# FFN hidden-activation path: most chunks move from weight-stationary blocks to token-major matmuls, with a 16-bit-plane DMA transpose replacing the TensorE transposes

A Trainium2 kernel in Tile, reviewed for correctness before it was run.

## The reference

~~~python
import math
import jax, jax.numpy as jnp
from jax import lax
import numpy as np
D_MODEL = 1024
BATCH = 1
SEQ = 256
DEPTH = 2
CHUNK = 64
Q_BLOCK = 128
ROPE_THETA = 10000.0
RMS_EPS = 1e-6
D_FF = 2816
DA_HEADS = 4
DA_HEAD_DIM = 64
DA_V_DIM = 2 * DA_HEAD_DIM
DA_WIDTH = DA_HEADS * DA_V_DIM
ML_HEADS = 4
ML_QK_DIM = 64
ML_V_DIM = 128
ML_WIDTH = ML_HEADS * ML_V_DIM
ML_CONV = 4
ML_QK_COLS = 2 * ML_HEADS * ML_QK_DIM
MIX_WIDTH = DA_WIDTH + ML_WIDTH
COLS = (DA_HEADS * 2 * DA_HEAD_DIM, DA_HEADS * 2 * DA_HEAD_DIM, DA_WIDTH,
        ML_QK_COLS, ML_WIDTH, ML_WIDTH, 2 * ML_HEADS)
SPLIT_IDX = tuple(int(s) for s in np.cumsum(COLS)[:-1])
IN_COLS = int(sum(COLS))
kernel_name = 'hybrid_diffattn_mlstm_macaron'
def _rmsnorm(x, g):
    xf = x.astype(jnp.float32)
    y = xf * lax.rsqrt(jnp.mean(xf * xf, axis=-1, keepdims=True) + RMS_EPS)
    return (y * g.astype(jnp.float32)).astype(x.dtype)
def _swiglu(h, w_in, w_out):
    gate, up = jnp.split(h @ w_in, 2, axis=-1)
    return (jax.nn.silu(gate) * up) @ w_out
def _rope(t, seq_len):
    d = t.shape[-1]
    inv_freq = ROPE_THETA ** (-jnp.arange(0, d, 2, dtype=jnp.float32) / d)
    ang = jnp.arange(seq_len, dtype=jnp.float32)[:, None] * inv_freq[None, :]
    cos, sin = jnp.cos(ang), jnp.sin(ang)
    t1, t2 = t[..., : d // 2], t[..., d // 2:]
    return jnp.concatenate([t1 * cos - t2 * sin, t2 * cos + t1 * sin], axis=-1)
def _diff_attention(q, k, v, lam_vecs, subln_g, lam_init):
    B, S, _ = q.shape
    q = q.reshape(B, S, DA_HEADS, 2, DA_HEAD_DIM).transpose(0, 2, 3, 1, 4)
    k = k.reshape(B, S, DA_HEADS, 2, DA_HEAD_DIM).transpose(0, 2, 3, 1, 4)
    v = v.reshape(B, S, DA_HEADS, DA_V_DIM).transpose(0, 2, 1, 3)
    q = _rope(q, S) * (DA_HEAD_DIM ** -0.5)
    k = _rope(k, S)
    lam = (jnp.exp(jnp.sum(lam_vecs[0] * lam_vecs[1]))
           - jnp.exp(jnp.sum(lam_vecs[2] * lam_vecs[3])) + lam_init)
    n_blk = S // Q_BLOCK
    q_blocks = q.reshape(B, DA_HEADS, 2, n_blk, Q_BLOCK, DA_HEAD_DIM).transpose(3, 0, 1, 2, 4, 5)
    key_chunk = jnp.arange(S) // CHUNK
    def block(args):
        q_blk, blk = args
        s = jnp.einsum('bhcqd,bhckd->bhcqk', q_blk, k)
        q_chunk = (blk * Q_BLOCK + jnp.arange(Q_BLOCK)) // CHUNK
        mask = key_chunk[None, :] <= q_chunk[:, None]
        p = jax.nn.softmax(jnp.where(mask, s, -jnp.inf), axis=-1)
        a = p[:, :, 0] - lam * p[:, :, 1]
        return jnp.einsum('bhqk,bhkd->bhqd', a, v)
    o = lax.map(block, (q_blocks, jnp.arange(n_blk)))
    o = o.transpose(1, 0, 3, 2, 4).reshape(B, S, DA_HEADS, DA_V_DIM)
    o = _rmsnorm(o, subln_g) * (1.0 - lam_init)
    return o.reshape(B, S, DA_WIDTH)
def _causal_conv(t, w, b):
    S = t.shape[1]
    tp = jnp.pad(t, ((0, 0), (ML_CONV - 1, 0), (0, 0)))
    y = b
    for j in range(ML_CONV):
        y = y + w[j] * tp[:, j:j + S]
    return y
def _mlstm(qk, v, o, gates, conv_w, conv_b, gate_b, norm_g):
    B, S, _ = v.shape
    NC = S // CHUNK
    qk = jax.nn.silu(_causal_conv(qk, conv_w, conv_b))
    q, k = jnp.split(qk, 2, axis=-1)
    def chunks(t, d):
        return t.reshape(B, NC, CHUNK, ML_HEADS, d).transpose(0, 3, 1, 2, 4)
    q = chunks(q, ML_QK_DIM) * (ML_QK_DIM ** -0.5)
    k = chunks(k, ML_QK_DIM)
    v = chunks(v, ML_V_DIM)
    g = (gates + gate_b).reshape(B, NC, CHUNK, 2, ML_HEADS).transpose(3, 0, 4, 1, 2)
    log_i = g[0]
    log_f = jax.nn.log_sigmoid(g[1])
    b = jnp.cumsum(log_f, axis=-1)
    b_last = b[..., -1]
    a = b_last[..., None] - b + log_i
    def step(carry, xs):
        C, n, m = carry
        k_c, v_c, a_c, bl = xs
        m_new = jnp.maximum(bl + m, a_c.max(-1))
        w = jnp.exp(a_c - m_new[..., None])
        decay = jnp.exp(bl + m - m_new)
        C_new = decay[..., None, None] * C + jnp.einsum('bhl,bhle,bhld->bhed', w, v_c, k_c)
        n_new = decay[..., None] * n + jnp.einsum('bhl,bhld->bhd', w, k_c)
        return (C_new, n_new, m_new), (C, n, m)
    init = (jnp.zeros((B, ML_HEADS, ML_V_DIM, ML_QK_DIM), jnp.float32),
            jnp.zeros((B, ML_HEADS, ML_QK_DIM), jnp.float32),
            jnp.zeros((B, ML_HEADS), jnp.float32))
    xs = (k.transpose(2, 0, 1, 3, 4), v.transpose(2, 0, 1, 3, 4),
          a.transpose(2, 0, 1, 3), b_last.transpose(2, 0, 1))
    _, (C_prev, n_prev, m_prev) = lax.scan(step, init, xs)
    C_prev = C_prev.transpose(1, 2, 0, 3, 4)
    n_prev = n_prev.transpose(1, 2, 0, 3)
    m_prev = m_prev.transpose(1, 2, 0)
    causal = jnp.tril(jnp.ones((CHUNK, CHUNK), dtype=bool))
    D = jnp.where(causal, b[..., :, None] - b[..., None, :] + log_i[..., None, :], -jnp.inf)
    m_inter = b + m_prev[..., None]
    m = jnp.maximum(m_inter, D.max(-1))
    w = jnp.exp(D - m[..., None]) * jnp.einsum('bhcjd,bhcsd->bhcjs', q, k)
    decay = jnp.exp(m_inter - m)
    num = (jnp.einsum('bhcjs,bhcse->bhcje', w, v)
           + decay[..., None] * jnp.einsum('bhcjd,bhced->bhcje', q, C_prev))
    den = w.sum(-1) + decay * jnp.einsum('bhcjd,bhcd->bhcj', q, n_prev)
    h = num / jnp.maximum(jnp.abs(den), jnp.exp(-m))[..., None]
    h = h.transpose(0, 2, 3, 1, 4).reshape(B, S, ML_HEADS, ML_V_DIM)
    h = _rmsnorm(h, norm_g).reshape(B, S, ML_WIDTH)
    return jax.nn.sigmoid(o) * h
def _mixer(h, w_in, w_out, lam_vecs, subln_g, lam_init, conv_w, conv_b, gate_b, ml_norm_g):
    proj = (h @ w_in).astype(jnp.float32)
    da_q, da_k, da_v, ml_qk, ml_v, ml_o, ml_g = jnp.split(proj, SPLIT_IDX, axis=-1)
    y_da = _diff_attention(da_q, da_k, da_v, lam_vecs, subln_g, lam_init)
    y_ml = _mlstm(ml_qk, ml_v, ml_o, ml_g, conv_w, conv_b, gate_b, ml_norm_g)
    y = jnp.concatenate([y_da, y_ml], axis=-1).astype(h.dtype)
    return y @ w_out
def setup_inputs(seed: int = 0) -> dict:
    key = jax.random.key(seed)
    ks = jax.random.split(key, 13)
    f32 = jnp.float32
    x = jax.random.normal(ks[0], (BATCH, SEQ, D_MODEL), f32)
    ffn_w_in = jax.random.normal(ks[1], (DEPTH, 2, D_MODEL, 2 * D_FF), f32) * D_MODEL ** -0.5
    ffn_w_out = jax.random.normal(ks[2], (DEPTH, 2, D_FF, D_MODEL), f32) * D_FF ** -0.5
    norm_gains = 1.0 + 0.05 * jax.random.normal(ks[3], (DEPTH, 6, D_MODEL), f32)
    mix_w_in = jax.random.normal(ks[4], (DEPTH, D_MODEL, IN_COLS), f32) * D_MODEL ** -0.5
    mix_w_out = jax.random.normal(ks[5], (DEPTH, MIX_WIDTH, D_MODEL), f32) * MIX_WIDTH ** -0.5
    da_lambda = 0.1 * jax.random.normal(ks[6], (DEPTH, 4, DA_HEAD_DIM), f32)
    da_subln_g = 1.0 + 0.05 * jax.random.normal(ks[7], (DEPTH, DA_V_DIM), f32)
    ml_conv_w = jax.random.normal(ks[8], (DEPTH, ML_CONV, ML_QK_COLS), f32) * ML_CONV ** -0.5
    ml_conv_b = 0.01 * jax.random.normal(ks[9], (DEPTH, ML_QK_COLS), f32)
    ml_gate_b = jnp.concatenate([
        0.1 * jax.random.normal(ks[10], (DEPTH, ML_HEADS), f32),
        jax.random.uniform(ks[11], (DEPTH, ML_HEADS), f32, minval=3.0, maxval=6.0)], axis=-1)
    ml_norm_g = 1.0 + 0.05 * jax.random.normal(ks[12], (DEPTH, ML_V_DIM), f32)
    return {'x': x, 'ffn_w_in': ffn_w_in, 'ffn_w_out': ffn_w_out, 'norm_gains': norm_gains,
            'mix_w_in': mix_w_in, 'mix_w_out': mix_w_out, 'da_lambda': da_lambda,
            'da_subln_g': da_subln_g, 'ml_conv_w': ml_conv_w, 'ml_conv_b': ml_conv_b,
            'ml_gate_b': ml_gate_b, 'ml_norm_g': ml_norm_g}
def reference(x, ffn_w_in, ffn_w_out, norm_gains, mix_w_in, mix_w_out, da_lambda,
              da_subln_g, ml_conv_w, ml_conv_b, ml_gate_b, ml_norm_g):
    for l in range(DEPTH):
        g = norm_gains[l]
        h = _swiglu(_rmsnorm(x, g[0]), ffn_w_in[l, 0], ffn_w_out[l, 0])
        x = x + 0.5 * _rmsnorm(h, g[1])
        lam_init = 0.8 - 0.6 * math.exp(-0.3 * l)
        h = _mixer(_rmsnorm(x, g[2]), mix_w_in[l], mix_w_out[l], da_lambda[l], da_subln_g[l],
                   lam_init, ml_conv_w[l], ml_conv_b[l], ml_gate_b[l], ml_norm_g[l])
        x = x + _rmsnorm(h, g[3])
        h = _swiglu(_rmsnorm(x, g[4]), ffn_w_in[l, 1], ffn_w_out[l, 1])
        x = x + 0.5 * _rmsnorm(h, g[5])
    return x
_drawn_inputs = setup_inputs
def setup_inputs(seed=0):
    import zlib
    import numpy as np
    out = dict(_drawn_inputs(seed))
    spreads = {}
    factors = {'ml_conv_b': 7.249}
    for name, (base, spread) in spreads.items():
        noise = np.random.default_rng([zlib.crc32(name.encode()), seed]).standard_normal(out[name].shape)
        drawn = base * np.exp(spread * noise) if base else spread * noise
        out[name] = __import__('jax').numpy.asarray(drawn.astype(out[name].dtype))
    for name, factor in factors.items():
        out[name] = (out[name] * factor).astype(out[name].dtype)
    return out
~~~

## The kernel before

This version passed the check below.

Parts that the change does not touch are left out, as marked.

~~~python
import contextlib
import math
import numpy as np
import concourse.bass as bass
from concourse import mybir
F32 = mybir.dt.float32
F32R = mybir.dt.float32r
AF = mybir.ActivationFunctionType
ALU = mybir.AluOpType
AX = mybir.AxisListType
PSUM = bass.MemoryType.PSUM
P = 128
D = 1024
S = 256
NT = S // P
L = 2
DFF = 2816
NC_FF = DFF // 256
KT = D // P
CH = P
EPS = 1e-6
BIG = -1.0e30
DEFER = 3
TURN = 2
AHEAD = 2
AT = (0, 2, 6, 6, 7, 22, 24, 24, 24, 24, 36, 40, 24, 46, 34, 50, 43, 52, 52, 57, 61, 60, 61, 67, 67, 69, 71, 78, 74, 74, 78, 84)
FIRST = """W6 V3 T000 T001 A000 A001 B000 B001 W1 V1 T002 T003 H00 L00 A002 A003 B002 B003 W1 V1 M000 H01 L01
    T100 T101 T102 T103 M001 H02 L02 A100 A101 B100 B101 A102 A103 B102 B103 M002 H03 L03
    T010 T011 T012 T013 M100 A010 A011 B010 B011 A012 A013 B012 B013 T110 T111 T112 T113 M101 M102 M003 M103
    H10 L10 A110 A111 B110 B111 H11 L11 A112 A113 B112 B113 M010 M110 M011 M111 H12 L12 M012 M112 H13 L13 M013 M113"""
SCRATCH = 1024
FILL = 896
CFILL = 384
PIECES_FFN = 3 * NC_FF
MIX_GROUPS = (1536, 0, 512, 2048, 1024, 2560)
PIECES_MIX = 2 * len(MIX_GROUPS) + 4
PIECES_LAYER = 2 * PIECES_FFN + PIECES_MIX
C1 = (("wg", (L, KT, 8)), ("rope", (2, NT, 64)), ("convw", (L, 4, 4)), ("convb", (L, 4)),
      ("gda", (L,)), ("gml", (L,)), ("gateb", (L, 8)))
def _lam_init(l):
    return 0.8 - 0.6 * math.exp(-0.3 * l)
def _pack(inp):
    f32 = np.float32
    x = np.asarray(inp["x"])
    w_in, w_out = np.asarray(inp["ffn_w_in"]), np.asarray(inp["ffn_w_out"])
    m_in, m_out = np.asarray(inp["mix_w_in"]), np.asarray(inp["mix_w_out"])
    g = np.asarray(inp["norm_gains"])
    w = np.empty((L * PIECES_LAYER, P, 2048), f32)
    def ffn(at, l, f):
        a = w_in[l, f].reshape(2, 4, P, 2, NC_FF, 256)
        a = a.transpose(4, 0, 2, 1, 3, 5).reshape(NC_FF, 2, P, 2048)
        b = w_out[l, f].reshape(NC_FF, 2, P, D).transpose(0, 2, 1, 3).reshape(NC_FF, P, 2048)
        order = [a[0, 0], a[0, 1]]
        for c in range(1, NC_FF):
            order += [a[c, 0], a[c, 1], b[c - 1]]
        for piece in order + [b[NC_FF - 1]]:
            w[at] = piece
            at += 1
    for l in range(L):
# ... lines 60 to 62 left out
        for n, lo in enumerate(MIX_GROUPS):
            a = m_in[l][:, lo:lo + 512].reshape(2, 4, P, 512).transpose(0, 2, 1, 3)
            w[at + 2 * n:at + 2 * n + 2] = a.reshape(2, P, 2048)
        at += 2 * len(MIX_GROUPS)
        w[at:at + 4] = m_out[l].reshape(4, 2, P, D).transpose(0, 2, 1, 3).reshape(4, P, 2048)
        ffn(at + 4, l, 1)
# ... lines 69 to 79 left out
    inv = (f32(10000.0) ** (-np.arange(0, 64, 2, dtype=f32) / f32(64))).astype(f32)
    ang = np.arange(S, dtype=f32)[:, None] * inv[None, :]
    cos, sin = np.cos(ang).astype(f32), np.sin(ang).astype(f32)
    rope = np.stack([np.concatenate([cos, cos], 1), np.concatenate([-sin, sin], 1)])
    s = np.arange(P)[:, None]
    j = np.arange(P)[None, :]
    mask = np.where((s // CH == j // CH) & (s <= j), 0.0, BIG).astype(f32)
    first = (np.arange(S) % CH == 0)
# ... lines 88 to 90 left out
    parts = {
        "wg": m_in[:, :, 3072:3080].reshape(L, KT, P, 8).transpose(2, 0, 1, 3),
        "rope": rope.reshape(2, NT, P, 64).transpose(2, 0, 1, 3),
        "convw": np.asarray(inp["ml_conv_w"]).reshape(L, 4, 4, P).transpose(3, 0, 2, 1),
        "convb": np.asarray(inp["ml_conv_b"]).reshape(L, 4, P).transpose(2, 0, 1),
        "gda": np.asarray(inp["da_subln_g"]).T,
        "gml": np.asarray(inp["ml_norm_g"]).T,
        "gateb": everywhere(inp["ml_gate_b"]),
    }
    arrays["c1"] = np.concatenate([parts[n].reshape(P, -1) for n, _ in C1], 1)
    arrays["mask"] = mask
    arrays["scan"] = np.ascontiguousarray(np.broadcast_to(scan.reshape(1, 512), (100, 512)))
    return arrays
class _Trunk:
    def __init__(self, tc, a, out, pools):
        self.tc, self.nc, self.a, self.out = tc, tc.nc, a, out
        self.const, self.wr, self.wl, self.wh, self.tr, self.k2, self.k4, self.ded, self.hp, self.sm, self.ps = pools
        self.piece_at = 0
        self.n = 0
        self.turns = []
        self.halves = 0
        self.both = [None, None]
        self.lend = True
    def name(self, s):
        self.n += 1
        return f"{s}_{self.n}"
    TAGS = {"kwn": ("kwn", 1), "aT0": ("aT0", 1), "aT1": ("aT1", 1)}
    for _n in ("nat", "ra", "rb", "rv", "tmp", "y", "so", "xg"):
        TAGS[_n] = ("ev", 5)
    def t2(self, nm, shape=(P, 512), dt=F32):
        tag, bufs = self.TAGS.get(nm, ("k2", 4))
        return self.k2.tile(list(shape), dt, tag=tag, bufs=bufs, name=self.name(nm))
    def t4(self, nm, shape):
        return self.k4.tile(list(shape), F32, tag="k4", name=self.name(nm))
    def small(self, nm, shape, bufs=None):
        return self.sm.tile(list(shape), F32, tag=nm, name=self.name(nm))
    def junk_tile(self, n=512):
        return self.k2.tile([P, n], mybir.dt.bfloat16, tag="junk", bufs=2, name=self.name("junk"))
    def bank(self, tag, shape=(P, 512)):
        return self.ps.tile(list(shape), F32, tag=tag, name=self.name(tag))
    def bank_pin(self, shape=(P, 512)):
        return self.ps.tile(list(shape), F32, tag="pin", bufs=2, name=self.name("pin"))
    def bank_tr(self, shape=(P, 512)):
        return self.ps.tile(list(shape), F32, tag="ptr", bufs=2, name=self.name("ptr"))
    def bank_bk(self, shape=(P, 512)):
        return self.ps.tile(list(shape), F32, tag="bk", bufs=4, name=self.name("bk"))
    def constants(self):
        t = self.const.tile([P, P + L * 3 * KT], F32, name="c_0")
        self.nc.scalar.dma_start(t, self.a["c0"])
        self.ident, self.gpre = t[:, 0:P], t[:, P:]
    def constants_mix(self):
        nc, a = self.nc, self.a
        c1 = self.const.tile([P, sum(math.prod(v) for _, v in C1)], F32, name="c_1")
        self.after(nc.sync.dma_start(c1, a["c1"]), [self.load])
        at = 0
        for name, shape in C1:
            n = math.prod(shape)
            dims = " ".join("abc"[:len(shape)])
            v = c1[:, at:at + n].rearrange(f"p ({dims}) -> p {dims}", **dict(zip("abc", shape)))
            setattr(self, name, v)
            at += n
        self.scan = self.const.tile([100, 2, S], F32, name="c_scan")
        self.after(nc.sync.dma_start(self.scan.rearrange("p a b -> p (a b)"), a["scan"]), [self.load])
        for l in range(L):
            nc.gpsimd.tensor_scalar(self.gda[:, l:l + 1], self.gda[:, l:l + 1], 1.0 - _lam_init(l), None, op0=ALU.mult)
        nc.gpsimd.tensor_scalar(self.gml, self.gml, 0.5, None, op0=ALU.mult)
        self.wgc = self.const.tile([P, L, KT, 16], F32R, name="c_wgc")
        ia = nc.scalar.activation(self.wgc[:, :, :, 0:8], self.wg, AF.Copy)
        iv = nc.vector.tensor_tensor(self.wgc[:, :, :, 8:16], self.wg, self.wgc[:, :, :, 0:8].bitcast(F32), op=ALU.subtract)
        mraw = self.t2("mraw", (P, P))
        self.after(nc.sync.dma_start(mraw, a["mask"]), [self.load])
        self.mask = self.const.tile([P, P], F32R, name="c_mask")
        self.identr = self.const.tile([P, P], F32R, name="c_identr")
        nc.scalar.activation(self.mask, mraw, AF.Copy)
        self.after(nc.scalar.activation(self.identr, self.ident, AF.Copy), [ia])
        lamv = self.t2("lamv", (P, L, 4, 64))
        self.after(nc.sync.dma_start(lamv.rearrange("p l a b -> p l (a b)"), a["lam"].partition_broadcast(P)), [self.load])
        prod = self.t2("lamp", (P, L, 2, 64))
        nc.vector.tensor_tensor(prod, lamv[:, :, 0::2, :], lamv[:, :, 1::2, :], op=ALU.mult)
        sums = self.const.tile([P, L, 2], F32, name="c_lams")
        nc.vector.tensor_reduce(sums, prod, axis=AX.X, op=ALU.add)
        self.lamsum = sums
        self.neglam = self.const.tile([P, L], F32, name="c_neglam")
        self.g2 = self.ded.tile([P, NT, 2, 4, 32], F32, name="g2")
        nc.gpsimd.memset(self.g2, 0.0)
        self.hot = self.const.tile([100, 4], F32, name="c_hot")
        ih = nc.vector.tensor_reduce(self.hot, self.ident[0:100].rearrange("p (a b) -> p b a", a=4)[:, 0:4, :], axis=AX.X,
                                     op=ALU.add)
        self.after(ih, [iv])
        self.ul = self.ded.tile([100, S], F32R, name="ul")
# ... lines 181 to 183 left out
        self.md = self.ded.tile([100, NT, 4, P], F32R, name="md")
        nc.gpsimd.memset(self.md.bitcast(F32), 0.0)
        for t in range(NT):
            i = nc.scalar.activation(self.md[0:36, t], self.hot[0:36].unsqueeze(2).broadcast_to([36, 4, P]), AF.Copy)
            self.after(i, [ia])
        self.hotp = self.const.tile([P, 2, P], F32R, name="c_hotp")
# ... lines 190 to 192 left out
        self.qk = self.ded.tile([P, 4, S], F32, name="qk")
        self.qd = self.ded.tile([P, 2, CH], F32, name="qd")
        self.vx = self.ded.tile([P, NT, 4, P + 1], F32, name="vx")
        self.wt = self.ded.tile([P, NT, 2, 2, P], F32, name="wt")
        nc.gpsimd.memset(self.vx, 1.0)
        self.xpad = self.ded.tile([P, 4, S + 3], F32, name="xpad")
        nc.gpsimd.memset(self.xpad[:, :, 0:3], 0.0)
        self.ex = self.ded.tile([P, 2, CH], F32, name="ex")
        self.eh = self.ded.tile([P, CH], F32R, name="eh")
        for v in (self.ex, self.eh.bitcast(F32)):
            nc.gpsimd.memset(v, 0.0)
        self.gT = self.ded.tile([P, NT, P], F32, name="gT")
        nc.gpsimd.memset(self.gT, 0.0)
    def after(self, ins, others):
        for o in others:
            self.tc.add_manual_dep(ins.ins, o.ins.name, mybir.DependencyInfo(
                mybir.DependencyClass.NoSync, mybir.DependencyReason.DATA), reason="turn")
    def table(self, name, last=None):
        self.loaded = self.nc.scalar.preload_act_table_set(name)
        self.after(self.loaded, self.users + ([last] if last else []))
        self.users = []
    def func(self, *args, **kw):
        i = self.nc.scalar.activation(*args, **kw)
        self.after(i, [self.loaded])
        self.users.append(i)
        return i
    def piece(self):
        parts = self.begin_piece()
        return [parts(), parts()]
    def begin_piece(self):
        nc, i = self.nc, self.piece_at
        self.piece_at += 1
        raw = self.raw_tile(i)
        self.load = nc.sync.dma_start(raw.rearrange("p a b -> p (a b)"), self.a["w"][i])
        js = iter(range(2))
        def part():
            j = next(js)
            lo, hi = self.half_tiles(i, j)
            ia = nc.scalar.activation(hi, raw[:, j], AF.Copy)
            iv = nc.vector.tensor_tensor(lo, raw[:, j], hi.bitcast(F32), op=ALU.subtract)
            for oa, ov in self.turns.pop(0) if self.turns else ():
# ... lines 234 to 237 left out
    def half_tiles(self, i, j):
        pools = (self.k4, "k4", self.k4, "k4") if self.lend and self.halves % 10 in (2, 5, 8) else (self.wl, "wl", self.wh, "wh")
        self.halves += 1
        return [pools[n].tile([P, 1024], F32R, tag=pools[n + 1], name=f"{nm}_{i}_{j}") for n, nm in ((0, "wl"), (2, "wh"))]
    def raw_tile(self, i):
        return self.wr.tile([P, 2, 1024], F32, tag="wr", name=f"wr_{i}")
    def start(self):
# ... lines 245 to 264 left out
        load_w(sp, 1, 2, 2)
    def first_chunk(self, pins, xT):
        nc = self.nc
        ptr, th, tl, hi, lo = {}, {}, {}, {}, {}
# ... lines 269 to 294 left out
        def M(t, i, k):
            wh, wl = self.cols({k // 2: (hi[i, k // 2], lo[i, k // 2])}, k)
            xh, xl = th[t, i][:, k], tl[t, i][:, k]
            start, stop = (i, k) == (0, 0), (i, k) == (1, 3)
            nc.tensor.matmul(pins[t], xh, wh, start=start, stop=False)
            nc.tensor.matmul(pins[t], xl, wh, start=False, stop=False)
            nc.tensor.matmul(pins[t], xh, wl, start=False, stop=stop)
        ops = dict(T=T, A=A, B=B, H=H, L=L, M=M, W=self.warm, V=lambda n: self.warm(n, P))
        for step in FIRST.split():
            ops[step[0]](*(int(c) for c in step[1:]))
    def warm(self, n, cols=512):
        bank = self.bank_bk()
        one = self.nc.const_aps.tensor(1.0, (P, 1), mybir.dt.bfloat16)
        for _ in range(n):
            self.nc.tensor.matmul(bank[:, 0:cols], one.broadcast_to([P, P]), one.broadcast_to([P, cols]), start=True, stop=True)
    @staticmethod
    def cols(piece, k):
        c = slice((k % 2) * 512, (k % 2) * 512 + 512)
        hi, lo = piece[k // 2]
        return hi[:, c], lo[:, c]
    def mm3(self, ps, xh, xl, wh, wl, start, stop):
        mm = self.nc.tensor.matmul
        mm(ps, xh, wh, start=start, stop=False)
        mm(ps, xh, wl, start=False, stop=False)
        mm(ps, xl, wh, start=False, stop=stop)
    def operand(self, part, t, new):
        if new:
            self.both[part] = self.tr.tile([P, 4, 2 * NT, P], F32R, tag="both", name=self.name("both"))
        return self.both[part][:, :, t, :], self.both[part][:, :, NT + t, :]
    def rsqrt(self, ss, width=1):
        r = self.small(f"rs{width}", (P, width))
# ... lines 326 to 329 left out
    def prenorm_half(self, t, gi, hf):
        nc, x = self.nc, self.x[t]
        ptr = self.bank_tr((P, 4, P))
        for k in range(4):
            nc.tensor.transpose(ptr[:, k, :], x[:, (4 * hf + k) * P:(4 * hf + k + 1) * P], self.ident)
        xg = self.t2("xg", (P, 4, P))
        th, tl = self.operand(hf, t, t == 0)
        gcol = self.gpre[:, gi * KT + 4 * hf:gi * KT + 4 * hf + 4]
        nc.vector.tensor_tensor(xg, ptr, gcol.unsqueeze(2).broadcast_to([P, 4, P]), op=ALU.mult)
        ia = nc.scalar.activation(th, xg, AF.Copy)
        iv = nc.vector.tensor_tensor(tl, xg, th.bitcast(F32), op=ALU.subtract)
        self.last = (ia, iv)
        return th, tl
    def square(self, t, hf, ss):
# ... lines 344 to 354 left out
    def load_gpost(self, gi):
        g = self.const.tile([P, D], F32, tag="gpost", bufs=1, name=self.name("gpost"))
        self.after(self.nc.sync.dma_start(g, self.a["gpost"][gi].partition_broadcast(P)), [self.load])
        return g
    def postnorm(self, t, po, g, half, store=False):
        nc, x = self.nc, self.x[t]
        ss = self.small("ssp", (P, 2))
        tmp = [self.t2("tmp") for _ in range(2)]
        def square(hf):
            return nc.scalar.activation(self.junk_tile(), po[hf], AF.Square, scale=1.0 / (16 if half else 32),
                                        accum_out=ss[:, hf:hf + 1])
        def scaled(hf):
            nc.vector.tensor_tensor(tmp[hf], po[hf], g[:, hf * 512:hf * 512 + 512], op=ALU.mult)
        square(0)
        scaled(0)
        ia = square(1)
        r = self.rsqrt_sum(ss, EPS * (4 if half else 1))
        scaled(1)
        for lo, n in ((0, 512), (512, 256), (768, 256)) if store else ((0, 512), (512, 512)):
            c, k = slice(lo, lo + n), slice(lo % 512, lo % 512 + n)
            iv = nc.vector.scalar_tensor_tensor(x[:, c], tmp[lo // 512][:, k], r, x[:, c], op0=ALU.mult, op1=ALU.add)
            if store:
                (nc.scalar if lo == 512 else nc.sync).dma_start(self.out[t][:, c], x[:, c])
        return ia, iv
    def run(self, phases):
        xT, r, last = [], [], []
        def enter(t, ph):
            xT.append(self.prenorm(t, ph))
            last.append(self.last)
        region = contextlib.ExitStack()
        post = []
        for ph in range(phases):
            half = ph % 3 != 1
            now = (xT, r)
            seen = 0
            self.turns = [[], [], [], [], last[:1], post] if ph else []
            for step in (self.ffn if half else self.mixer)(now, ph):
                if step == "second":
                    enter(1, ph)
                    r.append(self.rstd(1))
                    self.turns = [last[1:]] * 6
                elif step == "running":
                    region.close()
                elif step == "middle":
                    if ph == 0:
                        self.constants_mix()
                elif step == "ending":
                    region.enter_context(self.tc.manual_schedule(engines={mybir.EngineType.PE}))
                elif step == "next":
                    if ph + 1 < phases:
                        xT, r, last = [], [], []
                        enter(0, ph + 1)
                else:
                    post = [self.postnorm(seen, step[1], step[2], half, ph + 1 == phases)]
                    seen += 1
                    if seen == NT and ph + 1 < phases:
                        r.append(self.rstd(0))
        region.close()
    def ffn_hidden(self, pin, r):
        nc = self.nc
        sil = self.t2("sil", (P, 256))
        self.func(sil, pin[:, 0:256], AF.Silu, scale=r)
        h = self.t2("h", (P, 256))
        nc.vector.scalar_tensor_tensor(h, pin[:, 256:512], r, sil, op0=ALU.mult, op1=ALU.mult)
        return h
    def ffn_split(self, h):
        nc = self.nc
        ptr = self.bank_tr((P, 2, P))
        for k in range(2):
            nc.tensor.transpose(ptr[:, k, :], h[:, k * P:(k + 1) * P], self.ident)
        hh, hl = self.ffn_operand()
        self.ffn_hilo(ptr, hh, hl)
        return [(hh[:, k, :], hl[:, k, :]) for k in range(2)]
    def ffn_operand(self):
        return [self.hp.tile([P, 2, P], F32R, tag=n, name=self.name(n)) for n in ("hh", "hl")]
    def ffn_hilo(self, h, hh, hl):
        self.nc.scalar.activation(hh, h, AF.Copy)
        self.nc.vector.tensor_tensor(hl, h, hh.bitcast(F32), op=ALU.subtract)
    def ffn_evac(self, pin, r):
        return self.ffn_split(self.ffn_hidden(pin, r))
    def token_scales(self, r):
        nc = self.nc
        ptr = self.bank_tr((P, NT * P))
        for t in range(NT):
            nc.tensor.transpose(ptr[:, t * P:(t + 1) * P], r[t].broadcast_to([P, P]), self.ident)
        rows = self.const.tile([P, NT * P], F32, tag="rows", bufs=1, name=self.name("rows"))
        nc.scalar.activation(rows, ptr, AF.Copy)
        return rows
    def ffn_block(self, bank, rows):
        nc, n = self.nc, NT * P
        su = self.t2("su", (P, 2, n))
        for i in range(2):
            nc.scalar.activation(su[:, i], bank[i][:, n:2 * n], AF.Copy)
            nc.vector.tensor_tensor(su[:, i], bank[i][:, 0:n], su[:, i], op=ALU.add)
            nc.vector.tensor_tensor(su[:, i], su[:, i], rows, op=ALU.mult)
            if i == 0:
                self.func(su[:, 0], su[:, 0], AF.Silu)
        nc.vector.tensor_tensor(su[:, 1], su[:, 1], su[:, 0], op=ALU.mult)
        return su[:, 1].rearrange("p (t j) -> p t j", t=NT)
    def ffn_turned(self, banks, rows, late):
        ops = [self.ffn_operand() for _ in range(2)]
        for j in range(2):
            h = self.ffn_block(banks[j], rows)
            if late:
                for t in range(NT):
                    self.ffn_hilo(h[:, t], *(v[:, j] for v in ops[t]))
            else:
                self.ffn_hilo(h, *ops[j])
        return [[tuple(v[:, j] for v in ops[t]) if late else tuple(v[:, t] for v in ops[j]) for j in range(2)] for t in range(NT)]
    def ffn(self, pre, gi_post):
        xT, r = pre
        def in_piece(t, kh, pin, w):
            xh, xl = xT[t][kh]
            for k in range(4):
                self.mm3(pin, xh[:, k, :], xl[:, k, :], *self.cols(w, k),
                         start=kh == 0 and k == 0, stop=kh == 1 and k == 3)
        def out_part(c, t, h, wo):
            for hf in range(2):
                for k in range(2):
                    self.mm3(po[t][hf], *h[t][k], *self.cols(wo, 2 * k + hf),
                             start=c == 0 and k == 0, stop=c == NC_FF - 1 and k == 1)
        def in_turned(banks, w, both, last):
            blocks = [(banks[j][i], slice(i * 256 + j * P, i * 256 + j * P + P)) for j in range(2) for i in range(2)]
            for group, khs in ((blocks, (0,)), (blocks[:2], (1,)), (blocks[2:], (1,))) if last else ((blocks, (0, 1)),):
                for kh in khs:
                    for b, c in group:
                        for k in range(4):
                            self.nc.tensor.matmul(b, self.cols(w[kh], k)[0][:, c], both[kh][:, k].rearrange("p i t -> p (i t)"),
                                                  start=kh == 0 and k == 0, stop=False, skip_group_check=True)
                for b, c in group:
                    for kh in khs:
                        for k in range(4):
                            self.nc.tensor.matmul(b[:, 0:NT * P], self.cols(w[kh], k)[1][:, c], both[kh][:, k, 0:NT].rearrange("p i t -> p (i t)"),
                                                  start=False, stop=kh == 1 and k == 3, skip_group_check=True)
        po, pend = None, []
        if not xT:
            xT += [[], []]
            pins = [self.bank_bk() for _ in range(NT)]
            self.piece_at = 2
            with self.tc.manual_schedule(engines={mybir.EngineType.PE, mybir.EngineType.Activation, mybir.EngineType.DVE}):
                self.first_chunk(pins, xT)
            self.turns = [[(self.cast, self.split)]]
            for t in range(NT):
                ss = self.small("ss", (P, 2))
                for hf in range(2):
                    self.after(self.square(t, hf, ss), [self.cast])
                r.append(self.rsqrt_sum(ss, EPS))
            h = [self.ffn_evac(pins[t], r[t]) for t in range(NT)]
            begin = 1
        else:
            w0 = [self.piece(), self.piece()]
            w1 = [self.piece()]
            pa, pa1 = self.bank_pin(), self.bank_pin()
            in_piece(0, 0, pa, w0[0])
            in_piece(0, 1, pa, w0[1])
            ha = self.ffn_hidden(pa, r[0])
            yield "second"
            in_piece(0, 0, pa1, w1[0])
            ha = self.ffn_split(ha)
            pb = self.bank_pin()
            in_piece(1, 0, pb, w0[0])
            in_piece(1, 1, pb, w0[1])
            yield "running"
            w1.append(self.piece())
            in_piece(0, 1, pa1, w1[1])
            hb = self.ffn_evac(pb, r[1])
            pend = [(0, [ha, hb], self.piece())]
            pb1 = self.bank_pin()
            ha1 = self.ffn_evac(pa1, r[0])
            in_piece(1, 0, pb1, w1[0])
            in_piece(1, 1, pb1, w1[1])
            po = [[self.bank_bk() for _ in range(2)] for _ in range(NT)]
            for t in range(NT):
                out_part(0, t, *pend[0][1:])
            pend = []
            h = [ha1, self.ffn_evac(pb1, r[1])]
            begin = 2
        for c in range(begin, NC_FF):
            ws = [self.piece(), self.piece()]
            pend.append((c - 1, h, self.piece()))
            if c == 3:
                g = self.load_gpost(gi_post)
                yield "middle"
            if c < TURN:
                pins = [self.bank_pin() for _ in range(NT)]
                for kh in range(2):
                    for t in range(NT):
                        in_piece(t, kh, pins[t], ws[kh])
                h = [self.ffn_evac(pins[t], r[t]) for t in range(NT)]
            else:
                if c == TURN:
                    rows, both = self.token_scales(r), list(self.both)
                banks = [[self.bank_pin() for _ in range(2)], [self.bank_tr() for _ in range(2)]]
                in_turned(banks, ws, both, c == NC_FF - 1)
                if c == NC_FF - 1:
                    break
                h = self.ffn_turned(banks, rows, c > NC_FF - DEFER - 1)
            if len(pend) == DEFER - 1 or po is None:
                if po is None:
                    po = [[self.bank_bk() for _ in range(2)] for _ in range(NT)]
                cc, hc, wo = pend.pop(0)
                for t in range(NT):
                    out_part(cc, t, hc, wo)
        yield "ending"
        pend.append((c, self.ffn_turned(banks, rows, True), self.piece()))
        for p in pend:
            out_part(p[0], 0, *p[1:])
        yield "done", po[0], g
        for p in pend[:-1]:
            out_part(p[0], 1, *p[1:])
        yield "next"
        out_part(pend[-1][0], 1, *pend[-1][1:])
        yield "done", po[1], g
    def mixer(self, pre, gi_post):
        m = _Mixer(self, pre, gi_post // 3)
        ws = [self.piece(), self.piece()]
        self.lend = False
        ws1 = [self.piece()]
        pins, pins1 = [self.bank_pin()], [self.bank_pin()]
        m.part(0, 0, pins[0], ws[0])
        m.part(0, 1, pins[0], ws[1])
        m.gate_part(0)
        m.conv_input(0, pins[0])
        yield "second"
        m.part(0, 0, pins1[0], ws1[0])
        m.conv_input_t(0)
        pins.append(self.bank_pin())
        ws1.append(self.piece())
        m.gate_part(1)
        gpost = []
        m.traverse(self, pins[1], ws, pins1, ws1, lambda: gpost.append(self.load_gpost(gi_post)))
        gpost = gpost[0]
        self.lend = True
        ws = [self.piece() for _ in range(4)]
        po = [[self.bank_bk() for _ in range(2)] for _ in range(NT)]
        def outp(t, part, hf):
            for k in range(4):
                yh, yl = m.yT[t][part]
                self.mm3(po[t][hf], yh[:, k, :], yl[:, k, :], *self.cols(ws[2 * part + k // 2], 2 * (k % 2) + hf),
                         start=part == 0 and k == 0, stop=part == 1 and k == 3)
        outp(0, 0, 0)
# ... lines 596 to 599 left out
        outp(0, 1, 1)
        yield "done", po[0], gpost
        outp(1, 0, 0)
        outp(1, 0, 1)
        yield "next"
        outp(1, 1, 0)
        outp(1, 1, 1)
        yield "done", po[1], gpost
    def lambdas(self):
        nc = self.nc
        self.func(self.lamsum, self.lamsum, AF.Exp)
        for i in range(L):
            n = self.neglam[:, i:i + 1]
            nc.vector.tensor_tensor(n, self.lamsum[:, i, 1:2], self.lamsum[:, i, 0:1], op=ALU.subtract)
            nc.vector.tensor_scalar(n, n, -_lam_init(i), None, op0=ALU.add)
class _Mixer:
    def __init__(self, tr, pre, l):
        self.tr, self.l = tr, l
        self.xT, self.r = pre
        self.yT = [[None, None] for _ in range(NT)]
        self.conved = None
        self.rot, self.qkT, self.so, self.p = [], [], [], {}
        self.aT, self.lsum, self.hn, self.y = [None] * NT, [None] * NT, [None] * NT, [None] * NT
        nc = tr.nc
        self.T, self.mm, self.act = nc.tensor.transpose, nc.tensor.matmul, nc.scalar.activation
        self.stt, self.tt = nc.vector.scalar_tensor_tensor, nc.vector.tensor_tensor
        self.ts = nc.vector.tensor_scalar
    def traverse(self, tr, pin, ws, pins1, ws1, load_gpost):
        steps = [(lambda k=k: self.part_step(1, k // 4, k % 4, pin, ws[k // 4])) for k in range(8)]
        late = {8: [lambda: self.conv_input(1, pin)]}
        def group(evac, pieces, pins, order=((0, 0), (0, 1), (1, 0), (1, 1))):
            for kh, t in order:
                for k in range(4):
                    steps.append(lambda t=t, kh=kh, k=k: self.part_step(t, kh, k, pins(t), pieces[kh]))
                if kh == 1:
                    late.setdefault(len(steps), []).append(lambda t=t: evac(pins(t), t))
        def new_bank():
            banks = {}
            def get(t):
                if t not in banks:
                    banks[t] = tr.bank_pin()
                return banks[t]
            return get
        b1 = {0: pins1[0]}
        def pin1(t):
            if t not in b1:
                b1[t] = tr.bank_pin()
            return b1[t]
        group(self.rope, ws1, pin1, order=((1, 0), (0, 1), (1, 1)))
        casts = []
        for evac in (self.rope, self.values_ml, self.values_da, self.output_gate):
            at = len(steps)
            pieces = [[None, None], [None, None]]
            for kh in range(2):
                begin = []
                for j in range(2):
                    def cast(kh=kh, j=j, pieces=pieces, begin=begin):
                        if not begin:
                            begin.append(tr.begin_piece())
                        pieces[kh][j] = begin[0]()
                    casts.append((at + 8 * kh + 2 * j, cast))
            group(evac, pieces, new_bank())
        stages = {}
        for at, stage in self.stages():
            stages.setdefault(at, []).append(stage)
        stages.setdefault(50, []).append(load_gpost)
        for s in range(len(steps) + 1):
            while casts and casts[0][0] <= s + AHEAD:
                casts.pop(0)[1]()
            for f in late.get(s, []) + stages.get(s, []):
                f()
            if s < len(steps):
                steps[s]()
    def stages(self):
# ... lines 674 to 706 left out
        ))
    def part(self, t, kh, pin, w):
        for k in range(4):
            self.part_step(t, kh, k, pin, w)
    def part_step(self, t, kh, k, pin, w):
        xh, xl = self.xT[t][kh]
        self.tr.mm3(pin, xh[:, k, :], xl[:, k, :], *self.tr.cols(w, k), start=kh == 0 and k == 0, stop=kh == 1 and k == 3)
    def transposed(self, a, tag="ptr"):
        ptr = self.tr.bank_tr((P, 4, P)) if tag == "ptr" else self.tr.bank_bk((P, 4, P))
        for b in range(4):
            self.T(ptr[:, b, :], a[:, b * P:(b + 1) * P], self.tr.ident)
        return ptr
    def hilo(self, ptr, gain, part, t):
        th, tl = self.tr.operand(part, t, t == 0)
        self.act(th, ptr, AF.Copy, scale=gain)
        self.stt(tl, ptr, gain, th.bitcast(F32), op0=ALU.mult, op1=ALU.subtract)
        return th, tl
    def conv_input(self, t, pin):
        tr = self.tr
        if t == 0:
# ... lines 727 to 731 left out
    def conv_input_t(self, t):
        self.act(self.xpad[:, :, 3 + t * P:3 + (t + 1) * P], self.transposed(self.nat), AF.Copy)
    def conv(self, blocks):
        tr, l = self.tr, self.l
        if self.conved is None:
# ... lines 737 to 847 left out
    def intra_weights(self):
# ... lines 849 to 856 left out
        for t in range(NT):
            for hh in range(2):
                eE = self.eE[t].rearrange("p (a b j) -> p a b j", a=2, b=2)
                self.stt(tr.wt[:, t, :, hh, :], pss[hh][:, t], 0.125, eE[:, :, hh, :], op0=ALU.mult, op1=ALU.mult)
    def rope(self, pin, t):
        tr, tt = self.tr, self.tt
        v, a, b = tr.t2("rv"), tr.t2("ra"), tr.t2("rb")
# ... lines 864 to 874 left out
    def roped(self, i, t, scale):
        if t == 0:
            self.qkT.append(self.tr.t4("qkT", (P, 4, S)))
        self.act(self.qkT[i][:, :, t * P:(t + 1) * P], self.transposed(self.rot[2 * i + t]), AF.Copy, scale=scale)
    def values_da(self, pin, t):
        if t == 0:
            self.vd = self.tr.t4("vd", (P, NT, 512))
# ... lines 882 to 944 left out
    def attended(self, t):
        y = self.transposed(self.y[t].rearrange("p h e -> p (h e)"))
        self.yT[t][0] = self.hilo(y, self.tr.gda[:, self.l:self.l + 1], 0, t)
    def values_ml(self, pin, t):
        with self.tr.tc.high_priority():
            self.act(self.tr.vx[:, t, :, 0:P], pin.rearrange("p (h e) -> p h e", h=4),
# ... lines 951 to 960 left out
    def numerators(self, t):
# ... lines 962 to 973 left out
        return num
    def output_gate(self, pin, t):
        tr = self.tr
        rh = tr.small("rhalf", (P, 1))
# ... lines 978 to 1004 left out
def _trunk(tc, a, out, phases=3 * L):
    nc = tc.nc
    with contextlib.ExitStack() as st:
        def pool(name, bufs, **kw):
            return st.enter_context(tc.tile_pool(name=name, bufs=bufs, **kw))
        fill = pool("fill", 1)
        fill.tile([P, FILL // 4], F32, name="fill")
        wr, wl, wh, trp, k4 = pool("wr", 3), pool("wl", 7), pool("wh", 7), pool("tr", 4), pool("k4", 6)
        hp, k2, const, ded = pool("hp", 4), pool("k2", 10), pool("const", 1), pool("ded", 1)
        const.tile([P, CFILL // 4], F32, name="cfill")
        pools = (const, wr, wl, wh, trp, k2, k4, ded, hp, pool("sm", 2), pool("ps", 1, space=PSUM))
        tr = _Trunk(tc, a, out, pools)
        tr.x = [tr.const.tile([P, D], F32, name=f"x{t}") for t in range(NT)]
# ... lines 1018 to 1021 left out
        tr.half = tr.const.tile([P, 16], F32, name="c_half")
        nc.gpsimd.memset(tr.half, -0.5)
        tr.run(phases)
def kernel(**inputs):
# ... lines 1026 to 1030 left out
    for name, v in _pack(inputs).items():
        arrays[f"in_{name}_dram"] = v
        aps[name] = nc.dram_tensor(f"in_{name}_dram", v.shape, mybir.dt.from_np(v.dtype), kind="ExternalInput").ap()
    out = nc.dram_tensor("out_0_dram", (NT, P, D), F32, kind="ExternalOutput").ap()
# ... lines 1035 to 1039 left out
~~~

## The change

The feed-forward chunks up to the last one now multiply in token-major form, and `TURN` rises from 2 to 10. The hidden tile for both token halves is split into low and high 16-bit planes, transposed SBUF to SBUF in one DMA, and rejoined into fp32 before the usual hi/lo split. This takes the transposes off TensorE and PSUM, so the two `ptr` banks can alternate with the two `pin` banks as chunk accumulators. The last chunk keeps the turned form so the tail needs no transpose.

~~~diff
--- before.py
+++ after.py
@@ -4,8 +4,9 @@
 import concourse.bass as bass
 from concourse import mybir
 F32 = mybir.dt.float32
 F32R = mybir.dt.float32r
+U16 = mybir.dt.uint16
 AF = mybir.ActivationFunctionType
 ALU = mybir.AluOpType
 AX = mybir.AxisListType
 PSUM = bass.MemoryType.PSUM
@@ -20,9 +21,9 @@
 CH = P
 EPS = 1e-6
 BIG = -1.0e30
 DEFER = 3
-TURN = 2
+TURN = 10
 AHEAD = 2
 AT = (0, 2, 6, 6, 7, 22, 24, 24, 24, 24, 36, 40, 24, 46, 34, 50, 43, 52, 52, 57, 61, 60, 61, 67, 67, 69, 71, 78, 74, 74, 78, 84)
 FIRST = """W6 V3 T000 T001 A000 A001 B000 B001 W1 V1 T002 T003 H00 L00 A002 A003 B002 B003 W1 V1 M000 H01 L01
     T100 T101 T102 T103 M001 H02 L02 A100 A101 B100 B101 A102 A103 B102 B103 M002 H03 L03
@@ -114,9 +115,9 @@
     def name(self, s):
         self.n += 1
         return f"{s}_{self.n}"
     TAGS = {"kwn": ("kwn", 1), "aT0": ("aT0", 1), "aT1": ("aT1", 1)}
-    for _n in ("nat", "ra", "rb", "rv", "tmp", "y", "so", "xg"):
+    for _n in ("nat", "ra", "rb", "rv", "tmp", "y", "so", "xg", "h", "planes", "turned", "hT"):
         TAGS[_n] = ("ev", 5)
     def t2(self, nm, shape=(P, 512), dt=F32):
         tag, bufs = self.TAGS.get(nm, ("k2", 4))
         return self.k2.tile(list(shape), dt, tag=tag, bufs=bufs, name=self.name(nm))
@@ -409,30 +410,30 @@
                     seen += 1
                     if seen == NT and ph + 1 < phases:
                         r.append(self.rstd(0))
         region.close()
-    def ffn_hidden(self, pin, r):
-        nc = self.nc
+    def ffn_hidden(self, pin, r, h):
         sil = self.t2("sil", (P, 256))
         self.func(sil, pin[:, 0:256], AF.Silu, scale=r)
-        h = self.t2("h", (P, 256))
-        nc.vector.scalar_tensor_tensor(h, pin[:, 256:512], r, sil, op0=ALU.mult, op1=ALU.mult)
-        return h
-    def ffn_split(self, h):
+        self.nc.vector.scalar_tensor_tensor(h, pin[:, 256:512], r, sil, op0=ALU.mult, op1=ALU.mult)
+    def ffn_planes(self, h):
         nc = self.nc
-        ptr = self.bank_tr((P, 2, P))
-        for k in range(2):
-            nc.tensor.transpose(ptr[:, k, :], h[:, k * P:(k + 1) * P], self.ident)
-        hh, hl = self.ffn_operand()
-        self.ffn_hilo(ptr, hh, hl)
-        return [(hh[:, k, :], hl[:, k, :]) for k in range(2)]
+        planes = self.t2("planes", (P, 2, 512), U16)
+        nc.scalar.activation(planes, h.rearrange("p t j -> p (t j)").bitcast(U16).rearrange("p (n u) -> p u n", u=2), AF.Copy)
+        turned = self.t2("turned", (P, 8, P), U16)
+        nc.sync.dma_start_transpose(turned, planes.rearrange("p u n -> p (u n)"))
+        hT = self.t2("hT", (P, 4, P))
+        nc.vector.tensor_copy(hT.rearrange("p b n -> p (b n)").bitcast(U16).rearrange("p (n u) -> p u n", u=2),
+                              turned.rearrange("p (u b) n -> p u (b n)", u=2))
+        ops = [self.ffn_operand() for _ in range(NT)]
+        for t in range(NT):
+            self.ffn_hilo(hT[:, 2 * t:2 * t + 2], *ops[t])
+        return [[tuple(v[:, k] for v in ops[t]) for k in range(2)] for t in range(NT)]
     def ffn_operand(self):
         return [self.hp.tile([P, 2, P], F32R, tag=n, name=self.name(n)) for n in ("hh", "hl")]
     def ffn_hilo(self, h, hh, hl):
         self.nc.scalar.activation(hh, h, AF.Copy)
         self.nc.vector.tensor_tensor(hl, h, hh.bitcast(F32), op=ALU.subtract)
-    def ffn_evac(self, pin, r):
-        return self.ffn_split(self.ffn_hidden(pin, r))
     def token_scales(self, r):
         nc = self.nc
         ptr = self.bank_tr((P, NT * P))
         for t in range(NT):
@@ -450,18 +451,15 @@
             if i == 0:
                 self.func(su[:, 0], su[:, 0], AF.Silu)
         nc.vector.tensor_tensor(su[:, 1], su[:, 1], su[:, 0], op=ALU.mult)
         return su[:, 1].rearrange("p (t j) -> p t j", t=NT)
-    def ffn_turned(self, banks, rows, late):
-        ops = [self.ffn_operand() for _ in range(2)]
+    def ffn_turned(self, banks, rows):
+        ops = [self.ffn_operand() for _ in range(NT)]
         for j in range(2):
             h = self.ffn_block(banks[j], rows)
-            if late:
-                for t in range(NT):
-                    self.ffn_hilo(h[:, t], *(v[:, j] for v in ops[t]))
-            else:
-                self.ffn_hilo(h, *ops[j])
-        return [[tuple(v[:, j] for v in ops[t]) if late else tuple(v[:, t] for v in ops[j]) for j in range(2)] for t in range(NT)]
+            for t in range(NT):
+                self.ffn_hilo(h[:, t], *(v[:, j] for v in ops[t]))
+        return [[tuple(v[:, j] for v in ops[t]) for j in range(2)] for t in range(NT)]
     def ffn(self, pre, gi_post):
         xT, r = pre
         def in_piece(t, kh, pin, w):
             xh, xl = xT[t][kh]
@@ -472,11 +470,11 @@
             for hf in range(2):
                 for k in range(2):
                     self.mm3(po[t][hf], *h[t][k], *self.cols(wo, 2 * k + hf),
                              start=c == 0 and k == 0, stop=c == NC_FF - 1 and k == 1)
-        def in_turned(banks, w, both, last):
+        def in_turned(banks, w, both):
             blocks = [(banks[j][i], slice(i * 256 + j * P, i * 256 + j * P + P)) for j in range(2) for i in range(2)]
-            for group, khs in ((blocks, (0,)), (blocks[:2], (1,)), (blocks[2:], (1,))) if last else ((blocks, (0, 1)),):
+            for group, khs in ((blocks, (0,)), (blocks[:2], (1,)), (blocks[2:], (1,))):
                 for kh in khs:
                     for b, c in group:
                         for k in range(4):
                             self.nc.tensor.matmul(b, self.cols(w[kh], k)[0][:, c], both[kh][:, k].rearrange("p i t -> p (i t)"),
@@ -498,66 +496,67 @@
                 ss = self.small("ss", (P, 2))
                 for hf in range(2):
                     self.after(self.square(t, hf, ss), [self.cast])
                 r.append(self.rsqrt_sum(ss, EPS))
-            h = [self.ffn_evac(pins[t], r[t]) for t in range(NT)]
+            h = self.t2("h", (P, NT, 256))
+            for t in range(NT):
+                self.ffn_hidden(pins[t], r[t], h[:, t])
+            h = self.ffn_planes(h)
             begin = 1
         else:
             w0 = [self.piece(), self.piece()]
             w1 = [self.piece()]
             pa, pa1 = self.bank_pin(), self.bank_pin()
             in_piece(0, 0, pa, w0[0])
             in_piece(0, 1, pa, w0[1])
-            ha = self.ffn_hidden(pa, r[0])
+            h = self.t2("h", (P, NT, 256))
+            self.ffn_hidden(pa, r[0], h[:, 0])
             yield "second"
             in_piece(0, 0, pa1, w1[0])
-            ha = self.ffn_split(ha)
             pb = self.bank_pin()
             in_piece(1, 0, pb, w0[0])
             in_piece(1, 1, pb, w0[1])
             yield "running"
             w1.append(self.piece())
             in_piece(0, 1, pa1, w1[1])
-            hb = self.ffn_evac(pb, r[1])
-            pend = [(0, [ha, hb], self.piece())]
+            self.ffn_hidden(pb, r[1], h[:, 1])
+            pend = [(0, self.ffn_planes(h), self.piece())]
             pb1 = self.bank_pin()
-            ha1 = self.ffn_evac(pa1, r[0])
+            h = self.t2("h", (P, NT, 256))
+            self.ffn_hidden(pa1, r[0], h[:, 0])
             in_piece(1, 0, pb1, w1[0])
             in_piece(1, 1, pb1, w1[1])
-            po = [[self.bank_bk() for _ in range(2)] for _ in range(NT)]
-            for t in range(NT):
-                out_part(0, t, *pend[0][1:])
-            pend = []
-            h = [ha1, self.ffn_evac(pb1, r[1])]
+            self.ffn_hidden(pb1, r[1], h[:, 1])
+            h = self.ffn_planes(h)
             begin = 2
         for c in range(begin, NC_FF):
             ws = [self.piece(), self.piece()]
             pend.append((c - 1, h, self.piece()))
             if c == 3:
                 g = self.load_gpost(gi_post)
                 yield "middle"
             if c < TURN:
-                pins = [self.bank_pin() for _ in range(NT)]
+                pins = [self.bank_pin() if c % 2 else self.bank_tr() for _ in range(NT)]
                 for kh in range(2):
                     for t in range(NT):
                         in_piece(t, kh, pins[t], ws[kh])
-                h = [self.ffn_evac(pins[t], r[t]) for t in range(NT)]
+                h = self.t2("h", (P, NT, 256))
+                for t in range(NT):
+                    self.ffn_hidden(pins[t], r[t], h[:, t])
+                h = self.ffn_planes(h)
             else:
-                if c == TURN:
-                    rows, both = self.token_scales(r), list(self.both)
+                rows, both = self.token_scales(r), list(self.both)
                 banks = [[self.bank_pin() for _ in range(2)], [self.bank_tr() for _ in range(2)]]
-                in_turned(banks, ws, both, c == NC_FF - 1)
-                if c == NC_FF - 1:
-                    break
-                h = self.ffn_turned(banks, rows, c > NC_FF - DEFER - 1)
-            if len(pend) == DEFER - 1 or po is None:
+                in_turned(banks, ws, both)
+                break
+            if len(pend) == DEFER - 1:
                 if po is None:
                     po = [[self.bank_bk() for _ in range(2)] for _ in range(NT)]
                 cc, hc, wo = pend.pop(0)
                 for t in range(NT):
                     out_part(cc, t, hc, wo)
         yield "ending"
-        pend.append((c, self.ffn_turned(banks, rows, True), self.piece()))
+        pend.append((c, self.ffn_turned(banks, rows), self.piece()))
         for p in pend:
             out_part(p[0], 0, *p[1:])
         yield "done", po[0], g
         for p in pend[:-1]:
~~~

## The check

The check is the build for the chip, then a run in the instruction-level simulator with its race detector on. The run must end, and the outputs must be finite and agree with the reference within bounds. The ways it can end:

A. it passes
B. a data race: two accesses to the same memory (SBUF, PSUM or DRAM) that nothing orders, a PSUM bank conflict among them
C. a semaphore race: a wait that different increments can meet, or an increment or clear that is not ordered with a wait and can change what the wait sees
D. deadlock or hang: instructions wait on each other for ever, whether the build finds the cycle, the simulator stops, or the run times out
E. NaN or inf turns up in an output or on the way
F. wrong values: finite, but they differ from the reference by more than the check allows
G. a read of memory that was never written or still holds another tile's data, or an access out of bounds
H. the build refuses the kernel: no space, an operand or instruction that the hardware rules do not allow, or a check of the builder such as low-precision accumulation
I. the chip stops the program with an error

## The review, before the run

**Layout of the transpose (least trusted).** `h` is `[P, 2, 256]` fp32, viewed as 1024 uint16 and split by `"p (n u) -> p u n"`, so plane column `u*512 + b*128 + p` is half `u` of hidden column `b*128+p`.
- If `dma_start_transpose` puts source column `blk*128+p` at `turned[p, blk, :]`, block `u*4+b` is half `u` of block `b`. That matches `"p (u b) n -> p u (b n)"`.
- The rejoin writes half `u` back to the same half of each word. `hT[:, 2*t:2*t+2]` is then token half `t`, `k` = 0 and 1, as `out_part` expects.
- The Trainium skill's DMA page asks for a HWDGE issuer, a 2-byte dtype, a partition count that is a multiple of 16, and an SBUF destination. All hold: SP, uint16, 128, SBUF.
- What stays open is whether the builder takes an SBUF source with a three-dimensional destination, and a `bitcast` that doubles the last dimension.

**Numerics.** The ACT copy takes uint16 through fp32. Values up to 65535 are below 2^24, so the bits survive. `ffn_hilo` and `mm3` are unchanged, and `r` scales gate and up as in the old `c < TURN` path.

**Transpose streams.** Every transpose is issued from `nc.sync`, so there is one stream. Tile orders ACT → DMA → DVE through the tiles.

**`ev` slots (5).** Each of `h`, `planes`, `turned` and `hT` is 2 KiB per partition, the old slot size, so the pool does not grow.
- Order at a phase start is `h0, xg, xg, planes0, turned0, hT0, h1, …`. Only `h0` is held across the two `xg` tiles.
- In the steady loop, `hT_{c-1}` may still be waiting while `h_c`, `planes_c`, `turned_c` and `hT_c` come up. That is five at most, and `h_c` goes free after `planes_c`.

**`hh`/`hl` slots (4 each).** A chunk takes two, one per token half.
- At c=2, chunks 0 and 1 hold all four, so chunk 2's `ffn_hilo` must wait for `out_part(0)`, which comes later in the code. That `out_part` does not depend on chunk 2 and TensorE is not in manual order there, so it can be scheduled first. The old loop relied on the same pattern.
- At "ending", `pend` is chunks 8, 9, 10. Manual TensorE order begins `out_part(8,0)`, `out_part(9,0)`, which frees two slots for chunk 10's two tiles before `out_part(10,0)`. This needs per-token tiles, and `ffn_planes` returns exactly that.

**Weight halves.** `wl`/`wh` 7 plus three `k4` pairs cover any ten consecutive halves. Postponing `out_part(0)` leaves `wo0, ws2a, ws2b, wo1` live at c=2: four contiguous pieces, eight halves. The next pieces follow that `out_part`.

**PSUM.** 2 `pin` + 2 `ptr` + 4 `bk` = 8 banks.
- In the loop up to c=9, even chunks use `ptr`, odd chunks `pin`. At c=10, `token_scales` takes one `ptr` after chunk 8's evacuation, and `banks` takes two of each.
- `po` is first written at c=2 in every FFN phase, after the first-chunk `bk` pins are evacuated. Start flags still key on `c == 0 and k == 0`, and `pend` pops chunk 0 first.

**Lifetimes of `r` and `both`.** `r[0]`, `r[1]` now live until c=10. The next visible `rsqrt_sum` is in `postnorm`, later in the code, so two slots suffice. `both` already lived to the last chunk, and `enter(0, ph+1)` replaces it only at "next".

**Control flow.** `po is None` is handled inside the `len(pend) == DEFER - 1` test. Phase 0 skips the pop at c=1 and pops at c=2; other phases first pop at c=2. `rows` and `both` are defined before `break`.

**Uninitialised reads.** Both halves of `h` are written before `planes`. `planes`, `turned` and `hT` are each covered whole by one instruction.

**SP queue.** Weight loads and transposes share it. The emitted order follows dependencies, so a transpose can delay a load but cannot form a cycle.

Chances: A 74%, B 2%, C 1%, D 5%, E 1%, F 5%, G 2%, H 9%, I 1%.

Forecast: A

## The result

The version passed the check. It also gave the right result on a Trainium2 chip.

## An earlier try

An earlier version of this change deadlocked:

~~~text
DeadlockException: Deadlock detected!
Tile hh_141_1529 (needed by I-1540, InstActivation from kernel.py::433) is waiting for a slot of tag 'hh' of pool 'hp' (bufs=2); all of that tag's slots are held by hh_123_1275, hh_133_1396.
Tile wr_38_2029 (needed by I-2030, InstDMACopy from kernel.py::227) is waiting for a slot of tag 'wr' of pool 'wr' (bufs=3); all of that tag's slots are held by wr_35_1718, wr_36_1819, wr_37_1938.
If the tiles on a line above must be live at the same time, raise bufs= for their tag or give some of them another tag.
  line 1033, in kernel: with tile.TileContext(nc, schedule_with_timeline_sim=True) as tc:
~~~

From that version to this one:

~~~diff
--- before.py
+++ after.py
@@ -418,23 +418,24 @@
     def ffn_planes(self, h):
         nc = self.nc
         planes = self.t2("planes", (P, 2, 512), U16)
         nc.scalar.activation(planes, h.rearrange("p t j -> p (t j)").bitcast(U16).rearrange("p (n u) -> p u n", u=2), AF.Copy)
         turned = self.t2("turned", (P, 8, P), U16)
         nc.sync.dma_start_transpose(turned, planes.rearrange("p u n -> p (u n)"))
         hT = self.t2("hT", (P, 4, P))
         nc.vector.tensor_copy(hT.rearrange("p b n -> p (b n)").bitcast(U16).rearrange("p (n u) -> p u n", u=2),
                               turned.rearrange("p (u b) n -> p u (b n)", u=2))
-        hh, hl = self.ffn_operand()
-        self.ffn_hilo(hT, hh.rearrange("p t k n -> p (t k) n"), hl.rearrange("p t k n -> p (t k) n"))
-        return [[(hh[:, t, k], hl[:, t, k]) for k in range(2)] for t in range(NT)]
+        ops = [self.ffn_operand() for _ in range(NT)]
+        for t in range(NT):
+            self.ffn_hilo(hT[:, 2 * t:2 * t + 2], *ops[t])
+        return [[tuple(v[:, k] for v in ops[t]) for k in range(2)] for t in range(NT)]
     def ffn_operand(self):
-        return [self.hp.tile([P, 2, 2, P], F32R, tag=n, name=self.name(n)) for n in ("hh", "hl")]
+        return [self.hp.tile([P, 2, P], F32R, tag=n, name=self.name(n)) for n in ("hh", "hl")]
     def ffn_hilo(self, h, hh, hl):
         self.nc.scalar.activation(hh, h, AF.Copy)
         self.nc.vector.tensor_tensor(hl, h, hh.bitcast(F32), op=ALU.subtract)
     def token_scales(self, r):
         nc = self.nc
         ptr = self.bank_tr((P, NT * P))
         for t in range(NT):
             nc.tensor.transpose(ptr[:, t * P:(t + 1) * P], r[t].broadcast_to([P, P]), self.ident)
         rows = self.const.tile([P, NT * P], F32, tag="rows", bufs=1, name=self.name("rows"))
@@ -446,24 +447,24 @@
         for i in range(2):
             nc.scalar.activation(su[:, i], bank[i][:, n:2 * n], AF.Copy)
             nc.vector.tensor_tensor(su[:, i], bank[i][:, 0:n], su[:, i], op=ALU.add)
             nc.vector.tensor_tensor(su[:, i], su[:, i], rows, op=ALU.mult)
             if i == 0:
                 self.func(su[:, 0], su[:, 0], AF.Silu)
         nc.vector.tensor_tensor(su[:, 1], su[:, 1], su[:, 0], op=ALU.mult)
         return su[:, 1].rearrange("p (t j) -> p t j", t=NT)
     def ffn_turned(self, banks, rows):
-        ops = self.ffn_operand()
+        ops = [self.ffn_operand() for _ in range(NT)]
         for j in range(2):
             h = self.ffn_block(banks[j], rows)
             for t in range(NT):
-                self.ffn_hilo(h[:, t], *(v[:, t, j] for v in ops))
-        return [[tuple(v[:, t, j] for v in ops) for j in range(2)] for t in range(NT)]
+                self.ffn_hilo(h[:, t], *(v[:, j] for v in ops[t]))
+        return [[tuple(v[:, j] for v in ops[t]) for j in range(2)] for t in range(NT)]
     def ffn(self, pre, gi_post):
         xT, r = pre
         def in_piece(t, kh, pin, w):
             xh, xl = xT[t][kh]
             for k in range(4):
                 self.mm3(pin, xh[:, k, :], xl[:, k, :], *self.cols(w, k),
                          start=kh == 0 and k == 0, stop=kh == 1 and k == 3)
         def out_part(c, t, h, wo):
             for hf in range(2):
@@ -1002,19 +1003,19 @@
         self.yT[t][1] = self.hilo(y, self.tr.gml[:, self.l:self.l + 1], 1, t)
 def _trunk(tc, a, out, phases=3 * L):
     nc = tc.nc
     with contextlib.ExitStack() as st:
         def pool(name, bufs, **kw):
             return st.enter_context(tc.tile_pool(name=name, bufs=bufs, **kw))
         fill = pool("fill", 1)
         fill.tile([P, FILL // 4], F32, name="fill")
         wr, wl, wh, trp, k4 = pool("wr", 3), pool("wl", 7), pool("wh", 7), pool("tr", 4), pool("k4", 6)
-        hp, k2, const, ded = pool("hp", 2), pool("k2", 10), pool("const", 1), pool("ded", 1)
+        hp, k2, const, ded = pool("hp", 4), pool("k2", 10), pool("const", 1), pool("ded", 1)
         const.tile([P, CFILL // 4], F32, name="cfill")
         pools = (const, wr, wl, wh, trp, k2, k4, ded, hp, pool("sm", 2), pool("ps", 1, space=PSUM))
         tr = _Trunk(tc, a, out, pools)
         tr.x = [tr.const.tile([P, D], F32, name=f"x{t}") for t in range(NT)]
         tr.early = {}
         tr.start()
         tr.users = []
         tr.table("silu_and_others")
         tr.half = tr.const.tile([P, 16], F32, name="c_half")
~~~

## Why

**Hidden operands, the decisive place.** The earlier try allocated one `[P, 2, 2, P]` tile per chunk for both token halves, with two slots, and deadlocked.
- The tile names can be counted. In that version a token-major chunk takes ten names: two banks, `h`, two `sil`, `planes`, `turned`, `hT`, `hh`, `hl`. So hh_123 and hh_133 are consecutive chunks.
- After hl_134 come one `ptr`, `rows` and four `banks`, then hh_141. So hh_141 belongs to `ffn_turned` at c = 10, and the holders are chunks 8 and 9.
- The wr_38 line places this in phase 0: its chunks end at piece 32, and 33 to 48 are the first mixer's.

In code order the holders come first, and the waiter is first written after `yield "ending"`. From there TensorE runs in code order: `out_part` for token half 0 of chunks 8, 9, 10, then half 1. A tile shared by both halves is free only after `out_part(8, 1)`. That stands behind `out_part(10, 0)`, which needs hh_141. This is a cycle.

The waiting weight load comes later in the code. Reading it as a result of the same stall is an inference.

**Why this version does not stall there.** `ops = [self.ffn_operand() for _ in range(NT)]` gives one tile per token half, with four slots. The bytes are unchanged: 2 × 2 KiB against 4 × 1 KiB per tag. At the end chunks 8 and 9 hold four slots. `out_part(8, 0)` and `out_part(9, 0)` depend on neither chunk 10 nor each other's second half, and they free two. Chunk 10 needs exactly two.

In the steady loop, chunk c's tiles also wait for `out_part(c - 2)`, which is written later in the code. No manual TensorE order is open there, so that work can go first.

**Bits through the planes.** `planes` and `turned` are uint16. ScalarE computes in fp32, and 65535 is far below 2^24, so its copy keeps every bit. Plane column `u*512 + b*128 + p` comes back in block `u*4 + b`, and `"p (u b) n -> p u (b n)"` rejoins it. Grouping as `(b u)` would mix low and high halves and give wrong values (not run).

**`ev` slots.** `h`, `planes`, `turned` and `hT` form a chain in which each tile is freed by the next step. Even if all four are counted together with `hT` of the chunk before, that makes five, the count of tag `ev`.

**PSUM.** In the loop up to c = 9, even chunks use `ptr` and odd ones `pin`. Chunk 10 takes two of each after `token_scales`. `po` is first written at c = 2 with chunk 0, so `start=c == 0 and k == 0` still opens each accumulation.

**Lifetimes.** `r` now stays live to c = 10. `self.both` was read up to c = 10 before the change too, and in an FFN phase the next `enter` replaces it at "next".

**Not settled.** No run shows fewer `ev` slots, another plane grouping, or the spare room in the weight pools. The bodies of `rsqrt_sum` and `rstd` lie in lines left out, and with them the tags they use; that they suffice is shown only by the passing run.

## On a chip

A simulator pass would leave open whether the crossbar transpose acts on real bytes as modelled; the Trainium skill's DMA page says DMA transposes in flight on two streams can silently corrupt each other. In the code shown, every DMA transpose is issued from `nc.sync`, so there is one stream, and the chip run also gave the right result. Nothing shown gives its speed or how often it was run.

## The review in hindsight

The forecast was right. The step that decided it is the slot count at the end: "Manual TensorE order begins `out_part(8,0)`, `out_part(9,0)`, which frees two slots for chunk 10's two tiles before `out_part(10,0)`. This needs per-token tiles". The earlier try failed in exactly that place, with tiles that joined the two token halves. The review also separated this region from the steady loop, where TensorE is not held to code order and this wait on later code did no harm.

Its doubt about whether the builder takes an SBUF source, a three-dimensional destination and the widening `bitcast` was fair: no line shown settles it, and only the build did. The bit-exactness argument and the index mapping were worked out with numbers, and the passing check agrees with them.

## What to carry to other kernels

Where an engine is held to code order, count slots by the last reader of each tile and not by bytes. A tile that joins two consumers is freed only by the later one, so the same memory cut into per-consumer tiles can remove a deadlock. Do the count also at the end of a deferred pipeline, where, as here, the most stages can be pending and the order fixed. When 32-bit data moves as 16-bit planes, keep the planes in an integer dtype whose values fp32 holds exactly, and follow one index through split, transpose and rejoin.
